# A change to a kernel

A Trainium2 kernel in Tile. Each change is traced through the code before it is run; then its result is given, and at the end why.

## The inputs

From the reference program:

~~~python
D_MODEL = 1024
BATCH = 1
SEQ = 256
DEPTH = 2
CHUNK = 64
HEAD_DIM = 64
D_POOL = D_MODEL // 4
POOL_WINDOWS = (2, 4, 8, 16)
N_POOL_GROUPS = len(POOL_WINDOWS)
POOL_GROUP = D_POOL // N_POOL_GROUPS
D_CHUNK = 3 * D_MODEL // 8
N_CHUNK_HEADS = D_CHUNK // HEAD_DIM
LEFT_CHUNKS = 8
BAND = (LEFT_CHUNKS + 1) * CHUNK
REL_CLIP = 128
D_SB = D_MODEL - D_POOL - D_CHUNK
N_SB_HEADS = D_SB // HEAD_DIM
SB_BLOCK = 128
D_IN = D_POOL + 3 * D_CHUNK + 3 * D_SB
D_FF = ((8 * D_MODEL // 3 + 127) // 128) * 128
N_EXPERTS = 8
TOP_K = 2
D_FF_EXPERT = D_FF
N_DENSE = (DEPTH + 1) // 2
N_MOE = DEPTH // 2
ALPHA = (2.0 * DEPTH) ** 0.25
BETA = (8.0 * DEPTH) ** -0.25
LN_EPS = 1e-5
RMS_EPS = 1e-6
NEG_INF = -1e30
GRID_W = 64
BLOCK = 128
NA_HEADS = 8
NA_ROW_K = 8
NA_COL_K = 16
SW_Q_HEADS = 8
SW_KV_HEADS = 2
SW_WINDOW = 128
DIFF_HEADS = 4
N_BRANCH = 3
BRANCH_W = 512
D_FF_2 = 2816
ROPE_THETA = 10000.0
EPS = 1e-6
NEG = -1e30
A_W = NA_HEADS * HEAD_DIM
B_QW = SW_Q_HEADS * HEAD_DIM
def setup_inputs(seed=0):
    out = dict(first_inputs(seed))
    for name, value in second_inputs(seed + 1).items():
        if name != "x":
            out[name + "_2"] = value
    return out
def setup_inputs(seed=0):
    import zlib
    import numpy as np
    out = dict(_drawn_inputs(seed))
    spreads = {}
    factors = {'pool_scale': 3.155, 'sw_sink_2': 8.0, 'diff_lambda_k1_2': 4.998, 'ffn2_post_g_2': 2.706}
    for name, (base, spread) in spreads.items():
        noise = np.random.default_rng([zlib.crc32(name.encode()), seed]).standard_normal(out[name].shape)
        drawn = base * np.exp(spread * noise) if base else spread * noise
        out[name] = __import__('jax').numpy.asarray(drawn.astype(out[name].dtype))
    for name, factor in factors.items():
        out[name] = (out[name] * factor).astype(out[name].dtype)
    return out
~~~

## The kernel

This version passes the check below. Parts that the changes do not touch are left out, as marked.

~~~python
import math
from contextlib import ExitStack
import numpy as np
import concourse.bass as bass
import concourse.tile as tile
from concourse import bass_utils, mybir
F32 = mybir.dt.float32
F32R = mybir.dt.float32r
BF16 = mybir.dt.bfloat16
I32 = mybir.dt.int32
AF = mybir.ActivationFunctionType
ALU = mybir.AluOpType
AX = mybir.AxisListType
PSUM = bass.MemoryType.PSUM
P = 128
D = 1024
S = 256
FF = 2816
NT = S // P
NK = D // P
NCH = FF // 256
NE = 8
DEPTH = 2
ALPHA = (2.0 * DEPTH) ** 0.25
# ... lines 25 to 27 left out
SLAB = 2048
POOL_WINDOWS = (2, 4, 8, 16)
def plan_columns(name, l, cols):
    return [("cols", name, l, tuple(cols), kq) for kq in range(2)]
def plan_rows(name, idx, n, base=0):
    return [("rows", name, idx, base + 256 * j) for j in range(n)]
def plan_ffn(names, idx):
    out = []
    def up(c):
        return [("up", names, idx, c, kq) for kq in range(2)]
    def down(c):
        return plan_rows(names[-1], idx, 1, 256 * c)
    out += up(0) + up(1)
    for c in range(2, NCH):
        out += down(c - 2) + up(c)
    out += down(NCH - 2) + down(NCH - 1)
# ... lines 44 to 54 left out
def stream_plan():
    plan = []
    for l in range(DEPTH):
        for ch in B1_CHUNKS:
            plan += plan_columns("w_in", l, ch)
        for j in range(4):
            plan.append(("rowpair", "w_out", l, B1_OUT_ROWS[2 * j], B1_OUT_ROWS[2 * j + 1]))
        if l % 2 == 0:
            plan += plan_ffn(("ffn_wg", "ffn_wu", "ffn_wd"), (l // 2,))
        else:
            for e in range(NE):
                plan += plan_ffn(("moe_wg", "moe_wu", "moe_wd"), (l // 2, e))
    for l in range(DEPTH):
        plan += plan_ffn(("ffn1_w_gu_2", "ffn1_w_down_2"), (l,))
        for c in range(3):
            plan += plan_columns("w_in_2", l, [(A0 + 512 * c, A0 + 512 * c + 512)])
        plan += plan_columns("w_in_2", l, [(B0, B0 + 512)])
        plan.append(("half", "w_in_2", l, B0 + 512))
# ... lines 73 to 82 stand in the diff
def lay_slab(item, inp, out):
    kind = item[0]
    if kind == "cols":
        _, name, l, cols, kq = item
        o = out.reshape(P, 4, 512)
        w = inp[name][l][512 * kq : 512 * kq + 512].reshape(4, P, -1)
        at = 0
        for a, b in cols:
            o[:, :, at : at + b - a] = w[:, :, a:b].transpose(1, 0, 2)
            at += b - a
    elif kind == "half":
        _, name, l, a = item
        w = inp[name][l][:, a : a + 256].reshape(8, P, 256)
        out.reshape(P, 8, 256)[:] = w.transpose(1, 0, 2)
    elif kind == "quad":
        _, name, idx, a = item
        w = inp[name][idx][:, a : a + 512].reshape(4, P, 512)
        out.reshape(P, 4, 512)[:] = w.transpose(1, 0, 2)
    elif kind == "up":
        _, names, idx, c, kq = item
# ... lines 103 to 109 left out
        r = slice(512 * kq, 512 * kq + 512)
        o[:, :, :256] = g[r].reshape(4, P, 256).transpose(1, 0, 2)
        o[:, :, 256:] = u[r].reshape(4, P, 256).transpose(1, 0, 2)
    elif kind == "rows":
        _, name, idx, r = item
        w = inp[name][idx][r : r + 256].reshape(2, P, 1024)
        out.reshape(P, 2, 1024)[:] = w.transpose(1, 0, 2)
    else:
        _, name, l, r0, r1 = item
        o = out.reshape(P, 2, 1024)
        o[:, 0] = inp[name][l][r0 : r0 + P]
# ... lines 121 to 127 stand in the diff
    f = np.float32
    c = np.zeros((P, CW), f)
    i = np.arange(P)
    c[:, C_IDENT : C_IDENT + P] = np.eye(P, dtype=f)
    c[:, C_IOTA : C_IOTA + P] = i[None, :]
    c[:, C_NTRI : C_NTRI + P] = -(i[:, None] >= i[None, :]).astype(f)
# ... lines 134 to 140 stand in the diff
    cos, sin = np.cos(ang.astype(np.float64)), np.sin(ang.astype(np.float64))
    sin[:, :32] *= -1.0
    for t in range(NT):
        r = slice(t * P, t * P + P)
        c[:, C_COS + 64 * t : C_COS + 64 * t + 64] = cos[r].astype(f)
        c[:, C_SIN + 64 * t : C_SIN + 64 * t + 64] = sin[r].astype(f)
    m = np.zeros((P, MW), f)
    for o in (0, 256):
        m[:, M_SB + o : M_SB + o + P] = np.where(i[:, None] < i[None, :], 0.0, -BIG)
        m[:, M_CH + o : M_CH + o + P] = np.where(i[None, :] // 64 <= i[:, None] // 64, 0.0, -BIG)
    col = i % 64
    j = np.arange(512) % 64
    start = np.clip(col - 8, 0, 48)
    ok = (j[None, :] >= start[:, None]) & (j[None, :] < start[:, None] + 16)
    m[:, M_A : M_A + 512] = np.where(ok, 0.0, -BIG)
    k = np.arange(256)
    for t in range(NT):
        ok = np.abs(i[:, None] + P * t - k[None, :]) <= 128
        m[:, M_B + 256 * t : M_B + 256 * t + 256] = np.where(ok, 0.0, -BIG)
    pool = np.zeros((P, 4, 384), f)
    tt = np.arange(S)
    for g, w in enumerate(POOL_WINDOWS):
        mt = np.zeros((S, S))
# ... lines 164 to 171 left out
class Vectors:
    def __init__(self):
        self.at, self.n = {}, 0
    def add(self, key, size):
        self.at[key] = self.n
# ... lines 177 to 190 left out
REL_W = 384
RPB_W = 128
class Program:
# ... lines 194 to 202 left out
        self.ps = pool("ps", 1, space=PSUM)
        self.gp = pool("gains", 4)
        self.sp = pool("small", 3)
        self.next_raw = self.next_split = self.freed = 0
        self.raw, self.slabs = {}, {}
        self.bg, self.begun, self.credit, self.every, self.width = [], set(), 0, 12, 2
        self.uid = 0
        self.setup()
    def nm(self, s):
        self.uid += 1
        return f"{s}_{self.uid}"
    def psum(self, tag, bufs, shape=(P, 512), dt=F32):
        return self.ps.tile(list(shape), dt, tag=tag, name=self.nm(tag), bufs=bufs)
    def mmp(self):
        return self.psum("mm", 2)
    def trp(self):
        return self.psum("tr", 2)
    def accp(self):
        return self.psum("acc", 4)
    def small(self, w, tag=None):
        if tag:
            return self.tp.tile([P, w], F32, tag=tag, name=self.nm("s"), bufs=1)
        return self.sp.tile([P, w], F32, tag=f"s{w}", name=self.nm("s"), bufs=8)
    def more(self, upto_split):
        nc = self.nc
        n = len(PLAN)
        while self.next_split < min(n, upto_split):
            i = self.next_split
            self.load(i + self.RAW)
            raw = self.raw.pop(i)
            hi = self.wp.tile([P, SLAB], F32R, tag="hi", name=f"hi_{i}")
            lo = self.wp.tile([P, SLAB], F32R, tag="lo", name=f"lo_{i}")
# ... lines 235 to 240 left out
    def load(self, upto):
        while self.next_raw < min(len(PLAN), upto):
            i = self.next_raw
            raw = self.rawp.tile([P, SLAB], F32, tag="raw", name=f"raw_{i}")
# ... lines 245 to 255 left out
    def free(self, upto):
        for i in range(self.freed, upto):
            self.slabs.pop(i)
        self.freed = upto
        self.more(upto + self.RING)
# ... lines 261 to 280 left out
    def finish(self, gens):
        while any(g in self.bg for g in gens):
            self.step()
    def setup(self):
        nc, cp = self.nc, self.cp
        self.ident = cp.tile([P, P], F32, name="ident")
        nc.scalar.dma_start(out=self.ident, in_=self.a["consts"][:, C_IDENT : C_IDENT + P])
        self.x = [cp.tile([P, D], F32, name=f"x{t}") for t in range(NT)]
# ... lines 289 to 294 left out
        self.xTh = cp.tile([P, NK, S], F32R, name="xTh")
        self.xTl = cp.tile([P, NK, S], F32R, name="xTl")
        self.xh = [self.xTh[:, :, t * P : t * P + P] for t in range(NT)]
        self.xl = [self.xTl[:, :, t * P : t * P + P] for t in range(NT)]
        self.iota = self.cst(C_IOTA, P)
        self.ones = self.cst(C_ONE, 1)
        cb = cp.tile([P, MW + 2 * P], BF16, name="constsb")
        for h in range(2):
            m = self.wide("masks")
            s = slice(h * (MW // 2), (h + 1) * (MW // 2))
            nc.sync.dma_start(out=m[:, : MW // 2], in_=self.a["masks"][:, s])
            nc.vector.tensor_copy(cb[:, s], m[:, : MW // 2])
        nc.vector.tensor_copy(cb[:, MW : MW + P], self.ident)
        nc.vector.tensor_copy(cb[:, MW + P :], self.cst(C_TRI, P))
        self.identb, self.trib = cb[:, MW : MW + P], cb[:, MW + P :]
        self.mask = {k: cb[:, o : o + w] for k, o, w in (("s", M_SB, 384), ("c", M_CH, 384), ("a", M_A, 512), ("b", M_B, 512))}
        self.negones = cp.tile([P, P], F32, name="negones")
        nc.gpsimd.memset(self.negones, -1.0)
        self.onesb = cp.tile([P, P], BF16, name="onesb")
        nc.gpsimd.memset(self.onesb, 1.0)
        self.junk = cp.tile([P, 512], BF16, name="junk")
        self.mhalf = cp.tile([P, 16], F32, name="mhalf")
        nc.gpsimd.memset(self.mhalf, -0.5)
    def wide(self, name):
        return self.gp.tile([P, D], F32, tag="g", name=self.nm(name))
    def cst(self, at, n):
        return self.c[:, at - P : at - P + n]
    def gain(self, key, l, off=0, n=D):
        t = self.wide("g")
        self.bcast(t[:, :n], key, l, off, n)
        return t
    def bcast(self, out, key, l, off, n):
        v = self.a["vecs"]
        src = bass.AP(tensor=v.tensor, offset=self.vec.at[(key, l)] + off, ap=[[0, P], [1, n]])
        self.nc.gpsimd.dma_start(out=out, in_=src)
    def mm3(self, out, xh, xl, wh, wl, start, stop):
        mm = self.nc.tensor.matmul
        mm(out, lhsT=xh, rhs=wh, start=start, stop=False)
        mm(out, lhsT=xh, rhs=wl, start=False, stop=False)
        mm(out, lhsT=xl, rhs=wh, start=False, stop=stop)
    def project(self, out, xh, xl, slabs, width=512):
        per = SLAB // width
        k = 0
        n = per * len(slabs)
        for s in slabs:
            hi, lo = self.slabs[s]
            for j in range(per):
                c = slice(j * width, j * width + width)
                self.mm3(out, xh[:, k, :], xl[:, k, :], hi[:, c], lo[:, c], k == 0, k == n - 1)
                k += 1
                self.tick(3 * width / 512)
# ... lines 346 to 359 stand in the diff
        nc = self.nc
        x = self.x[t]
        st = self.small(12)
        for h in range(2):
            nc.vector.bn_stats(st[:, 6 * h : 6 * h + 6], x[:, 512 * h : 512 * h + 512])
        mv = self.small(2)
        nc.vector.bn_aggr(mv, st.rearrange("p (a b) -> p a b", a=2))
        ve = self.small(1)
        nc.vector.tensor_scalar(ve, mv[:, 1:2], LN_EPS, None, ALU.add)
        r = self.small(1)
        self.rpow(r, ve)
        for h in range(2):
            s = slice(512 * h, 512 * h + 512)
            nc.vector.scalar_tensor_tensor(x[:, s], x[:, s], mv[:, 0:1], g[:, s], ALU.subtract, ALU.mult)
        for h in range(2):
            s = slice(512 * h, 512 * h + 512)
            nc.vector.scalar_tensor_tensor(x[:, s], x[:, s], r, b[:, s], ALU.mult, ALU.add)
    def rms_scale(self, ss, n, eps, mul=1.0):
        w = ss.shape[-1]
        e = self.small(w)
        m = 1.0 / (mul * mul)
        self.nc.vector.tensor_scalar(e, ss, m / n, m * eps, ALU.mult, ALU.add)
# ... lines 382 to 384 left out
    def row_scale(self, halves):
# ... lines 386 to 388 left out
        self.nc.vector.tensor_scalar(e, ss[:, 0:1], ss[:, 1:2], D * RMS_EPS, ALU.add, ALU.add)
        self.rpow(r, e)
        return r
    def rms_pre(self, t, g):
        u = self.wide("u")
        cut = [slice(512 * h, 512 * h + 512) for h in range(2)]
        r = self.row_scale(lambda h: self.x[t][:, cut[h]])
        for s in cut:
            self.nc.vector.scalar_tensor_tensor(u[:, s], self.x[t][:, s], 32.0, g[:, s], ALU.mult, ALU.mult)
        for s in cut:
            self.nc.vector.tensor_scalar(u[:, s], u[:, s], r, None, ALU.mult)
        self.transpose_x(t, u, self.xh[t], self.xl[t])
# ... lines 401 to 410 left out
        ps = self.mmp()
        self.project(ps, xh, xl, slabs)
        return self.glu(ps, hh, hl)
    def glu(self, ps, hh, hl):
# ... lines 415 to 418 left out
        def turn():
            tr = self.trp()
# ... lines 421 to 424 left out
    def down_unit(self, banks, hh, hl, slab, first, last):
        hi, lo = self.slabs[slab]
# ... lines 427 to 430 left out
    def ffn(self, toks, xh, xl, names, idx, done, mid=None):
        acc, H, turns = {}, {}, []
        def up(c, t, s):
            H[c, t] = [self.tp.tile([P, 2, P], F32R, tag=f"h{v}", name=self.nm("h"), bufs=3 * len(toks)) for v in "hl"]
            turn = self.up_unit(xh[t], xl[t], s, *H[c, t])
            settle()
            turns.append(turn)
# ... lines 438 to 440 left out
        def down(c, t, s):
            if t not in acc:
                acc[t] = [self.accp() for _ in range(2)]
            self.down_unit(acc[t], *H.pop((c, t)), s, c == 0, c == NCH - 1)
            settle()
        def take_up(c):
            return [i for kq in range(2) for i in self.take(1, ("up", names, idx, c, kq))]
# ... lines 448 to 450 left out
        for t in toks:
            up(0, t, u0)
            up(1, t, u1)
        self.free(u1[-1] + 1)
        for c in range(2, NCH - 1):
            d = take_down(c - 2)
            for t in toks:
                down(c - 2, t, d)
            self.free(d + 1)
            u = take_up(c)
            for t in toks:
                up(c, t, u)
            self.free(u[-1] + 1)
            if mid:
                mid(c)
        c = NCH - 1
        d = take_down(c - 2)
        for t in toks:
            down(c - 2, t, d)
# ... lines 470 to 484 stand in the diff
        self.free(d2 + 1)
    def to_features(self, dst, src, n, scale=1.0):
        ps = self.trp()
        for k in range(n):
            self.nc.tensor.transpose(ps[:, k * P : k * P + P], src[:, k * P : k * P + P], self.ident)
        self.nc.scalar.mul(dst, ps[:, : n * P].rearrange("p (k t) -> p k t", k=n), scale)
    def hybrid(self, l):
        nc, tc = self.nc, self.tc
        mm = nc.tensor.matmul
        with tc.tile_pool(name=f"hyb{l}", bufs=1) as tp:
            self.tp = tp
            t_ = lambda w, tag, dt=F32, bufs=1: tp.tile([P] + list(w), dt, tag=tag, name=self.nm(tag), bufs=bufs)
# ... lines 497 to 500 left out
            src = bass.AP(tensor=self.a["rel"].tensor, offset=l * 6 * REL_W, ap=[[1, P], [REL_W, 6], [1, 256]])
            q.dma_start(out=rel, in_=src)
            poolm = []
            for j in range(2):
                g = self.wide("poolm")
                q.dma_start(out=g[:, :768], in_=self.a["poolm"][:, 768 * j : 768 * j + 768])
                poolm.append(g[:, :768].rearrange("p (g t) -> p g t", g=2))
# ... lines 508 to 512 left out
            up = t_([NT, 256], "upool")
# ... lines 514 to 548 left out
            def finish(g, j, o, col, pre=None):
                if j == 0:
                    sq[g] = self.wide("sq").rearrange("p (j t) -> p j t", j=4)
                if pre is None:
                    nc.scalar.activation(sq[g][:, j, :], o, AF.Square)
                    s = col
                else:
                    nc.scalar.activation(sq[g][:, j, :], o, AF.Square, scale=pre)
                    s = self.small(1)
                    nc.vector.tensor_tensor(s, col, pre, ALU.mult)
                nc.scalar.activation(yh[g][:, j, :], o, AF.Identity, scale=s)
                nc.vector.scalar_tensor_tensor(
                    yl[g][:, j, :], o, s, yh[g][:, j, :].bitcast(F32), ALU.mult, ALU.subtract
                )
# ... lines 563 to 607 left out
            def chunk(j):
                both = []
                part = (slice(0, P), slice(P, 384))
                for i, h in enumerate((2 * j, 2 * j + 1)):
# ... lines 612 to 618 left out
                    mx, sm, rs = self.small(2), self.small(2), self.small(2)
# ... lines 620 to 635 left out
                for s in both:
                    yield
                    tr = self.trp()
# ... lines 639 to 670 left out
            s0, s1 = chunk_slabs(0), chunk_slabs(1)
# ... lines 672 to 689 left out
            def out(g, k, n, t, r):
                tt = slice(t * P, t * P + P)
                for h in range(2):
                    ps = self.mmp()
                    for j in range(n):
                        hi, lo = self.slabs[ws[(k + j) // 2]]
# ... lines 696 to 700 left out
            scale = {}
# ... lines 702 to 717 left out
    def mixer(self, l):
        nc, tc = self.nc, self.tc
        mm = nc.tensor.matmul
        with tc.tile_pool(name=f"mix{l}", bufs=1) as tp:
            self.tp = tp
            t_ = lambda w, tag, dt=F32, bufs=1: tp.tile([P] + list(w), dt, tag=tag, name=self.nm(tag), bufs=bufs)
            def rpb_bias(h):
                b = t_([6, 64], "rpb", bufs=3)
                for r in range(2):
                    src = bass.AP(
# ... lines 728 to 750 left out
            def proj(t, slabs, width=512):
                ps = self.mmp()
                self.project(ps[:, :width], self.xh[t], self.xl[t], slabs, width)
                return ps
# ... lines 755 to 776 left out
            def keys_first(p):
                tr = self.trp()
# ... lines 779 to 797 left out
            def head_a(h, q, k):
# ... lines 799 to 801 left out
                mx, sm, rs = self.small(2), self.small(2), self.small(2)
# ... lines 803 to 815 left out
            def head_b(h, q, k):
# ... lines 817 to 819 left out
                mx, sm, rs, es = self.small(2), self.small(2), self.small(2), self.small(2)
# ... lines 821 to 844 left out
            def head_c(h, q, k, v, o):
                pm, rs = [], self.small(4)
# ... lines 847 to 889 left out
                tr = self.trp()
# ... lines 891 to 894 left out
            s0, s1 = slabs2(A0), slabs2(A0 + 512)
# ... lines 896 to 899 left out
            s0 = slabs2(A0 + 1024)
            for t in range(NT):
                nc.scalar.copy(v[:, t, :], proj(t, s0))
            self.free(s0[-1] + 1)
# ... lines 904 to 906 left out
            s0 = slabs2(B0)
            s1 = self.take(1, ("half", "w_in_2", l))
            for t in range(NT):
                rope_feats(q, proj(t, s0), t, 0.125)
            for t in range(NT):
                ps = proj(t, s1, 256)
                w = t_([512], "pj", bufs=2)
# ... lines 914 to 918 left out
                nc.scalar.copy(v[:, t, :], ps[:, P:256])
            self.free(s1[-1] + 1)
            ob = oT()
            wb = self.beside([pair(head_b, j, q, k, v, lambda h: 64 * (h // 4), ob) for j in range(4)])
            self.finish(wa)
            q, k, v = qkv()
            for c, d, scale in ((0, q, 0.125), (1, k, 1.0), (2, None, None)):
                s0 = slabs2(C0 + 512 * c)
                for t in range(NT):
                    ps = proj(t, s0)
                    if d is None:
                        nc.scalar.copy(v[:, t, :], ps)
                    else:
                        rope_feats(d, ps, t, scale)
# ... lines 933 to 952 stand in the diff
                        for k in range(4):
                            w = slice(k * 512, k * 512 + 512)
                            self.mm3(ps, o[0][:, k, tt], o[1][:, k, tt], hi[:, w], lo[:, w], k == 0, k == 3)
                            self.tick(3)
                        g, d = gt[t], merged[t][:, f]
                        if n == 0:
                            nc.vector.scalar_tensor_tensor(d, g, 1.0, ps, ALU.add, ALU.mult)
# ... lines 960 to 976 stand in the diff
                for h in range(2):
                    for k in range(NK):
                        hi, lo = self.slabs[ws[k // 2]]
                        w = slice((k % 2) * 1024 + h * 512, (k % 2) * 1024 + h * 512 + 512)
                        self.mm3(
                            banks[h], self.xh[t][:, k, :], self.xl[t][:, k, :], hi[:, w], lo[:, w], k == 0, k == NK - 1
                        )
                self.rms_post(t, banks, gpost, 1.0)
                self.rms_pre(t, gpre)
            self.free(ws[-1] + 1)
    def dense(self, l):
        nc = self.nc
        g, b = self.gain("ln2_g", l), self.gain("ln2_b", l)
        def done(t, banks):
            for h in range(2):
                xs = self.x[t][:, 512 * h : 512 * h + 512]
                nc.vector.scalar_tensor_tensor(xs, xs, ALPHA, banks[h], ALU.mult, ALU.add)
            self.layer_norm(t, g, b)
            self.transpose_x(t, self.x[t], self.xh[t], self.xl[t])
        with self.tc.tile_pool(name=f"ffn{l}", bufs=1) as self.tp:
            self.ffn(range(NT), self.xh, self.xl, ("ffn_wg", "ffn_wu", "ffn_wd"), (l // 2,), done)
    def route(self, l, tp):
        nc = self.nc
        mm = nc.tensor.matmul
# ... lines 1001 to 1016 stand in the diff
        other, own = lg.unsqueeze(2).to_broadcast(sh), lg.unsqueeze(3).to_broadcast(sh)
        gt, eq = t_([NT, NE, NE], "gt"), t_([NT, NE, NE], "eq")
# ... lines 1019 to 1029 stand in the diff
        for i in range(2):
            nc.vector.tensor_scalar(m[i], rank, float(i), None, ALU.is_equal)
            nc.vector.tensor_tensor(tmp, lg, m[i], ALU.mult)
            nc.vector.tensor_reduce(v[i], tmp, AX.X, ALU.add)
        e, w = t_([NT], "e"), t_([NT], "w")
        nc.vector.tensor_tensor(e, v[1], v[0], ALU.subtract)
        nc.scalar.activation(e, e, AF.Exp)
# ... lines 1037 to 1069 stand in the diff
            with tc.For_i(0, NE, 1) as e:
                own = self.small(NE, tag="own")
                nc.vector.tensor_scalar(own, self.iota[:, :NE], cur, None, ALU.is_equal)
                nc.vector.tensor_scalar(cur, cur, 1.0, None, ALU.add)
                pos, gt = self.small(NT, tag="pos"), self.small(NT, tag="gt")
                for dst, src in ((pos, posm), (gt, gate)):
                    tmp = self.small(NT * NE, tag="tmp")
                    for t in range(NT):
                        nc.vector.tensor_tensor(tmp[:, NE * t : NE * t + NE], src[:, t], own, ALU.mult)
                    nc.vector.tensor_reduce(dst, tmp.rearrange("p (t e) -> p t e", t=NT), AX.X, ALU.add)
                nc.vector.tensor_scalar(pos, pos, -float(P), None, ALU.add)
                pm = self.tp.tile([P, NT, S], F32R, tag="pm", name=self.nm("pm"), bufs=1)
                for t in range(NT):
                    nc.vector.tensor_scalar(pm[:, t, :P], self.iota, pos[:, t : t + 1], None, ALU.is_equal)
                st = self.tp.tile([P, 2, S], F32R, tag="st", name=self.nm("st"), bufs=2)
                tr = self.trp()
                for t in range(NT):
                    nc.tensor.transpose(tr[:, t * P : t * P + P], pm[:, t, :P].bitcast(F32), self.ident)
                nc.scalar.copy(st[:, 0], tr[:, :S])
                xe = big("xel", [2, NK, P], F32R)
                for k in range(NK):
                    for i, src in enumerate((xth, xtl)):
                        ps = self.trp()
# ... lines 1093 to 1118 stand in the diff
        for h in range(2):
            f = slice(512 * h, 512 * h + 512)
            self.split(yh[:, f], yl[:, f], banks[h])
        for t in range(NT):
            for h in range(2):
                f = slice(512 * h, 512 * h + 512)
                ps = self.mmp()
                c = slice(t * P, t * P + P)
                mm(ps, lhsT=s[:, c], rhs=yh[:, f], start=True, stop=False)
# ... lines 1128 to 1165 stand in the diff
                    for i, src in enumerate((xth, xtl)):
                        for t in range(NT):
                            mm(
                                ps[:, i * S : i * S + S],
                                lhsT=src[t][:, k * P : k * P + P],
                                rhs=pm[:, t, :],
                                start=t == 0,
                                stop=t == NT - 1,
                            )
# ... lines 1175 to 1189 stand in the diff
                    g = gather(pr + 1)
                    nxt = next(g)
                    expert(2 * pr + 1, *cur, lambda c: next(g, None))
                    for _ in g:
# ... lines 1194 to 1203 stand in the diff
        def done(t, banks):
            self.rms_post(t, banks, gpost, 0.5)
            if gpre is not None:
                self.rms_pre(t, gpre)
            else:
                self.nc.sync.dma_start(out=self.a["out"][0, t * P : t * P + P, :], in_=self.x[t])
        with self.tc.tile_pool(name=f"{which}_{l}", bufs=1) as self.tp:
            self.ffn(range(NT), self.xh, self.xl, (f"{which}_w_gu_2", f"{which}_w_down_2"), (l,), done)
    def run(self):
# ... lines 1213 to 1216 left out
            if self.stop == step:
                for t in range(NT):
                    self.nc.sync.dma_start(out=self.a["out"][0, t * P : t * P + P, :], in_=self.x[t])
                return True
            return False
        for t in range(NT):
            self.transpose_x(t, self.x[t], self.xh[t], self.xl[t])
        for l in range(DEPTH):
# ... lines 1225 to 1236 stand in the diff
                return
            self.mixer(l)
            if over():
                return
            self.half_ffn(l, "ffn2", ("ffn1_pre_g_2", l + 1) if l + 1 < DEPTH else None)
            if l + 1 < DEPTH and over():
                return
        assert self.taken == len(PLAN)
def host_arrays(inp):
    f = np.float32
    a = {}
    w = np.empty((len(PLAN), P, SLAB), f)
    for i, item in enumerate(PLAN):
        lay_slab(item, inp, w[i])
    a["w"] = w
    a["x"] = np.ascontiguousarray(inp["x"][0])
    a["consts"], a["masks"], a["poolm"] = shape_constants()
    v = vector_map()
    flat = np.zeros((1, v.n), f)
    for (k, l), o in v.at.items():
        d = np.ravel(inp[k][l])
        flat[0, o : o + d.size] = d
    a["vecs"] = flat
    cols = np.zeros((DEPTH, P, 10), f)
    for l in range(DEPTH):
        for j, r in enumerate(B1_OUT_ROWS):
# ... lines 1263 to 1266 left out
    pw = np.zeros((DEPTH, P, 2, P), f)
# ... lines 1268 to 1271 left out
    at = np.minimum(np.arange(REL_W) - 127, 128) + 128
# ... lines 1273 to 1293 left out
~~~

## The check

Each version is built for the chip and then run in the instruction-level simulator with its race detector on. The run must end, and the outputs must be finite and agree with the reference within bounds. A version can fail by a data race, a semaphore race, a deadlock, NaN or inf, wrong values, a read of memory that it has not written, or a refusal by the build. The simulator fills memory that was never written with NaN and refuses most reads of bytes that still belong to an earlier tile. Tile gives a tile its slot at its first write; tiles of one tag take their slots in the order in which the code first writes them, while other ready work may be reordered; a deadlock over slots is found when the kernel is built.

## Change 1, to the kernel above

~~~diff
--- before.py
+++ after.py
@@ -73,10 +73,14 @@
         for c in range(3):
             plan += plan_columns("w_in_2", l, [(C0 + 512 * c, C0 + 512 * c + 512)])
         for n in range(3):
+            gates, values = [], []
             for c in range(2):
                 g = G0 + 1024 * n + 512 * c
-                plan += plan_columns("w_in_2", l, [(g, g + 512)])
-                plan.append(("quad", "w_branch_2", (l, n), 512 * c))
+                gates.append(plan_columns("w_in_2", l, [(g, g + 512)]))
+                values.append([("quad", "w_branch_2", (l, n), 512 * c)])
+            order = (0, 0, 1, 1) if n < 2 else (0, 1, 0, 1)
+            for i, c in enumerate(order):
+                plan += (gates if (i % 2 == 0 if n < 2 else i < 2) else values)[c]
         plan += plan_rows("w_out_2", (l,), 4)
         plan += plan_ffn(("ffn2_w_gu_2", "ffn2_w_down_2"), (l,))
     return plan
@@ -121,7 +125,7 @@
         o[:, 1] = inp[name][l][r1 : r1 + P]
 PLAN = stream_plan()
 MOE_FIRST = next(i for i, it in enumerate(PLAN) if it[0] == "up" and it[1][0] == "moe_wg")
-C_IDENT, C_IOTA, C_NTRI, C_TRI, C_LOW, C_ONE = 0, 128, 256, 384, 512, 576
+C_IDENT, C_IOTA, C_NTRI, C_TRI, C_LOW, C_ONE, C_SUM = 0, 128, 256, 384, 512, 576, 584
 C_COS, C_SIN, CW = 592, 720, 848
 M_SB, M_CH, M_A, M_B, MW = 0, 384, 768, 1280, 1792
 def shape_constants():
@@ -134,7 +138,8 @@
     c[:, C_TRI : C_TRI + P] = (i[:, None] < i[None, :]).astype(f)
     low = (np.arange(8)[None, :] < np.arange(8)[:, None]).astype(f)
     c[:, C_LOW : C_LOW + 64] = low.reshape(1, 64)
-    c[:, C_ONE : C_ONE + 16] = 1.0
+    c[:, C_ONE] = 1.0
+    c[:16, C_SUM : C_SUM + 8] = np.tile(np.eye(8, dtype=f), (2, 1))
     inv = f(10000.0) ** (-np.arange(0, 64, 2, dtype=f) / f(64))
     ang = np.arange(S, dtype=f)[:, None] * inv[None, :].astype(f)
     ang = np.concatenate([ang, ang], axis=-1)
@@ -346,14 +351,21 @@
     def split(self, hi, lo, src):
         self.nc.scalar.copy(hi, src)
         self.nc.vector.tensor_tensor(lo, src, hi.bitcast(F32), ALU.subtract)
+    def transpose_half(self, t, h, src, hi, lo, scale=None):
+        ps = self.trp()
+        for k in range(4):
+            f = 4 * h + k
+            self.nc.tensor.transpose(ps[:, k * P : k * P + P], src[:, f * P : f * P + P], self.ident)
+        v = ps.rearrange("p (k t) -> p k t", k=4)
+        hi, lo = hi[:, 4 * h : 4 * h + 4, :], lo[:, 4 * h : 4 * h + 4, :]
+        if scale is None:
+            self.split(hi, lo, v)
+        else:
+            self.nc.scalar.mul(hi, v, scale)
+            self.nc.vector.scalar_tensor_tensor(lo, v, scale, hi.bitcast(F32), ALU.mult, ALU.subtract)
     def transpose_x(self, t, src, hi, lo):
         for h in range(2):
-            ps = self.trp()
-            for k in range(4):
-                f = 4 * h + k
-                self.nc.tensor.transpose(ps[:, k * P : k * P + P], src[:, f * P : f * P + P], self.ident)
-            v = ps.rearrange("p (k t) -> p k t", k=4)
-            self.split(hi[:, 4 * h : 4 * h + 4, :], lo[:, 4 * h : 4 * h + 4, :], v)
+            self.transpose_half(t, h, src, hi, lo)
     def rpow(self, out, src):
         self.nc.gpsimd.tensor_tensor(out, src, self.mhalf[:, : src.shape[-1]], ALU.pow)
     def layer_norm(self, t, g, b):
@@ -470,15 +482,10 @@
         self.free(d + 1)
         u = take_up(c)
         d1, d2 = take_down(c - 1), take_down(c)
-        t0, rest = toks[0], toks[1:]
-        up(c, t0, u)
-        down(c - 1, t0, d1)
-        for t in rest:
+        for t in toks:
             up(c, t, u)
-        down(c, t0, d2)
-        done(t0, acc[t0])
-        self.free(u[-1] + 1)
-        for t in rest:
+            if t == toks[-1]:
+                self.free(u[-1] + 1)
             down(c - 1, t, d1)
             down(c, t, d2)
             done(t, acc[t])
@@ -933,20 +940,21 @@
                 self.free(s0[-1] + 1)
             self.finish(wb)
             merged = [t_([4, S], n, bufs=2).rearrange("p k t -> p (k t)") for n in "qk"]
-            def branch(n, o, wait=()):
+            def branch(n, o):
                 bg = self.gain("b_gate_2", l, n * D)
-                for c in range(2):
+                def gates(c, tags):
                     s0 = slabs2(G0 + 1024 * n + 512 * c)
+                    gt = [t_([512], tag, bufs=b) for tag, b in tags]
+                    for t in range(NT):
+                        ps = proj(t, s0)
+                        nc.vector.tensor_tensor(gt[t], ps, bg[:, 512 * c : 512 * c + 512], ALU.add)
+                        nc.scalar.activation(gt[t], gt[t], AF.Tanh, scale=0.5)
+                    self.free(s0[-1] + 1)
+                    return gt
+                def values(c, gt):
                     sb = self.take(1, ("quad", "w_branch_2", (l, n), 512 * c))[0]
                     f = slice(512 * c, 512 * c + 512)
-                    gt = [t_([512], f"gt{t}") for t in range(NT)]
-                    for t in range(NT):
-                        ps = proj(t, s0)
-                        nc.vector.tensor_tensor(gt[t], ps, bg[:, f], ALU.add)
-                        nc.scalar.activation(gt[t], gt[t], AF.Tanh, scale=0.5)
-                    self.free(s0[-1] + 1)
                     hi, lo = self.slabs[sb]
-                    self.finish(wait)
                     for t in range(NT):
                         ps = self.mmp()
                         tt = slice(t * P, t * P + P)
@@ -960,17 +968,25 @@
                         else:
                             nc.vector.scalar_tensor_tensor(g, g, 1.0, ps, ALU.add, ALU.mult)
                             nc.vector.tensor_tensor(d, d, g, ALU.add)
+                        if n == 2:
+                            self.transpose_half(t, c, merged[t], self.xh[t], self.xl[t], 0.5)
                     self.free(sb + 1)
+                own = [("gt0", 1), ("gt1", 1)]
+                if n < 2:
+                    for c in range(2):
+                        values(c, gates(c, own))
+                else:
+                    gt = [gates(0, [("pj", 2)] * 2), gates(1, own)]
+                    self.finish(wc)
+                    for c in range(2):
+                        values(c, gt[c])
             branch(0, oa)
             oc = oT()
             wc = self.beside([head_c(h, q, k, v, oc) for h in range(4)])
             branch(1, ob)
-            branch(2, oc, wc)
+            branch(2, oc)
             gpost = self.gain("mix_post_g_2", l)
             gpre = self.gain("ffn2_pre_g_2", l)
-            for t in range(NT):
-                nc.vector.tensor_scalar(merged[t], merged[t], 0.5, None, ALU.mult)
-                self.transpose_x(t, merged[t], self.xh[t], self.xl[t])
             ws = [self.take(1, ("rows", "w_out_2", (l,), 256 * j))[0] for j in range(4)]
             for t in range(NT):
                 banks = [self.accp() for _ in range(2)]
@@ -1001,16 +1017,18 @@
         t_ = lambda w, tag, dt=F32: tp.tile([P] + list(w), dt, tag=tag, name=self.nm(tag), bufs=1)
         rt = t_([NK, NE], "rt")
         nc.gpsimd.dma_start(out=rt, in_=self.a["router"][l // 2])
-        rh, rl = t_([NK, NE], "rh", F32R), t_([NK, NE], "rl", F32R)
-        self.split(rh, rl, rt)
+        rs = t_([NK, 2 * NE], "rs", F32R)
+        self.split(rs[:, :, :NE], rs[:, :, NE:], rt)
         ps = self.trp()
         for k in range(NK):
-            self.mm3(ps[:NE, :S], rh[:, k, :], rl[:, k, :], self.xTh[:, k, :], self.xTl[:, k, :], k == 0, k == NK - 1)
-        lt = tp.tile([NE, S], F32, tag="lt", name=self.nm("lt"), bufs=1)
-        nc.vector.tensor_copy(lt, ps[:NE, :S])
+            mm(ps[: 2 * NE, :S], lhsT=rs[:, k, :], rhs=self.xTh[:, k, :], start=k == 0, stop=False)
+            mm(ps[: 2 * NE, :S], lhsT=rs[:, k, :], rhs=self.xTl[:, k, :], start=False, stop=k == NK - 1)
+        lt = tp.tile([2 * NE, S], F32, tag="lt", name=self.nm("lt"), bufs=1)
+        nc.vector.tensor_copy(lt, ps[: 2 * NE, :S])
         ps = self.trp()
         for t in range(NT):
-            nc.tensor.transpose(ps[:, NE * t : NE * t + NE], lt[:, t * P : t * P + P], self.ident[:NE, :NE])
+            c = slice(NE * t, NE * t + NE)
+            mm(ps[:, c], lhsT=lt[:, t * P : t * P + P], rhs=self.cst(C_SUM, NE)[: 2 * NE], start=True, stop=True)
         lg = t_([NT, NE], "lg")
         nc.vector.tensor_copy(lg, ps[:, : NT * NE].rearrange("p (t e) -> p t e", t=NT))
         sh = [P, NT, NE, NE]
@@ -1019,11 +1037,23 @@
         low = self.cst(C_LOW, 64).rearrange("p (a b) -> p a b", a=NE)
         nc.vector.tensor_tensor(gt, other, own, ALU.is_gt)
         nc.vector.tensor_tensor(eq, other, own, ALU.is_equal)
-        for t in range(NT):
-            nc.vector.tensor_tensor(eq[:, t], eq[:, t], low, ALU.mult)
+        nc.vector.tensor_tensor(eq, eq, low.unsqueeze(1).to_broadcast(sh), ALU.mult)
         nc.vector.tensor_tensor(gt, gt, eq, ALU.add)
         rank = t_([NT, NE], "rank")
         nc.vector.tensor_reduce(rank, gt, AX.X, ALU.add)
+        sel = t_([NT, NE], "sel")
+        selb = t_([NT, NE], "selb", BF16)
+        nc.vector.tensor_scalar(selb, rank, 1.5, None, ALU.is_lt)
+        nc.vector.tensor_scalar(sel, rank, 1.5, None, ALU.is_lt)
+        ps = self.trp()
+        mm(ps[:, 0:NE], lhsT=self.trib, rhs=selb[:, 0], start=True, stop=True)
+        mm(ps[:, NE : 2 * NE], lhsT=self.trib, rhs=selb[:, 1], start=True, stop=False)
+        mm(ps[:, NE : 2 * NE], lhsT=self.onesb, rhs=selb[:, 0], start=False, stop=True)
+        pos = ps[:, : 2 * NE].rearrange("p (t e) -> p t e", t=NT)
+        posm = t_([NT, NE], "posm")
+        nc.vector.scalar_tensor_tensor(posm, pos, 1.0, sel, ALU.add, ALU.mult)
+        nc.vector.tensor_scalar(posm, posm, -1.0, None, ALU.add)
+        yield posm
         m = [t_([NT, NE], f"m{i}") for i in range(2)]
         v = [t_([NT], f"v{i}") for i in range(2)]
         tmp = t_([NT, NE], "tmp")
@@ -1037,33 +1067,22 @@
         nc.vector.tensor_scalar(w, e, 1.0, None, ALU.add)
         nc.vector.reciprocal(w, w)
         nc.vector.tensor_tensor(e, e, w, ALU.mult)
-        gate, posm = t_([NT, NE], "gate"), t_([NT, NE], "posm")
+        gate = t_([NT, NE], "gate")
         bw = lambda a: a.unsqueeze(2).to_broadcast([P, NT, NE])
         nc.vector.tensor_tensor(gate, m[0], bw(w), ALU.mult)
         nc.vector.tensor_tensor(tmp, m[1], bw(e), ALU.mult)
         nc.vector.tensor_tensor(gate, gate, tmp, ALU.add)
-        sel = t_([NT, NE], "sel")
-        selb = t_([NT, NE], "selb", BF16)
-        nc.vector.tensor_tensor(sel, m[0], m[1], ALU.add)
-        nc.vector.tensor_copy(selb, sel)
-        ps = self.trp()
-        mm(ps[:, 0:NE], lhsT=self.trib, rhs=selb[:, 0], start=True, stop=True)
-        mm(ps[:, NE : 2 * NE], lhsT=self.trib, rhs=selb[:, 1], start=True, stop=False)
-        mm(ps[:, NE : 2 * NE], lhsT=self.onesb, rhs=selb[:, 0], start=False, stop=True)
-        pos = ps[:, : 2 * NE].rearrange("p (t e) -> p t e", t=NT)
-        nc.vector.scalar_tensor_tensor(posm, pos, 1.0, sel, ALU.add, ALU.mult)
-        nc.vector.tensor_scalar(posm, posm, -1.0, None, ALU.add)
         ps = self.trp()
         for t in range(NT):
             mm(ps[:, :NE], lhsT=self.onesb, rhs=selb[:, t], start=t == 0, stop=t == NT - 1)
         most, count = t_([1], "most"), t_([1], "count", I32)
         nc.vector.tensor_reduce(most, ps[:, :NE], AX.X, ALU.max)
         nc.vector.tensor_copy(count, most)
-        return gate, posm, count
+        yield gate, count
     def crowded(self, gate, posm, count, xth, xtl):
         nc, tc = self.nc, self.tc
         mm = nc.tensor.matmul
-        big = lambda tag, shape, dt: self.tp.tile([P] + shape, dt, tag=tag, name=self.nm(tag), bufs=2)
+        big = lambda tag, shape, dt: self.tp.tile([P] + shape, dt, tag=tag, name=self.nm(tag), bufs=1)
         with tc.If(nc.values_load(count[0:1, 0:1], min_val=0, max_val=S) > P):
             cur = self.small(1, tag="cur")
             nc.vector.memset(cur, 0.0)
@@ -1093,26 +1112,26 @@
                         for t in range(NT):
                             mm(ps[:, :P], lhsT=src[t][:, k * P : k * P + P], rhs=pm[:, t, :P], start=t == 0, stop=t == NT - 1)
                         nc.scalar.copy(xe[:, i, k, :], ps[:, :P])
+                hi, lo = [a.rearrange("p k t -> p (k t)") for a in (self.xTh, self.xTl)]
                 def slab(j):
                     raw = big("xeh", [SLAB], F32)
                     nc.sync.dma_start(out=raw, in_=self.a["w"][bass.ds(e * (3 * NCH) + (MOE_FIRST + j), 1)].squeeze(0))
-                    hi, lo = big("xeh", [SLAB], F32R), big("xel", [SLAB], F32R)
                     self.split(hi, lo, raw)
-                    return hi, lo
                 acc = [self.accp() for _ in range(2)]
                 for c in range(NCH):
                     ps = self.mmp()
                     for kq in range(2):
-                        hi, lo = slab(2 * c + kq if c < 2 else 3 * c - 1 + kq)
+                        slab(2 * c + kq if c < 2 else 3 * c - 1 + kq)
                         for j in range(4):
                             k, w = 4 * kq + j, slice(512 * j, 512 * j + 512)
                             self.mm3(ps, xe[:, 0, k, :], xe[:, 1, k, :], hi[:, w], lo[:, w], k == 0, k == NK - 1)
                     h = [self.tp.tile([P, 2, P], F32R, tag=f"h{v}", name=self.nm("h"), bufs=3) for v in "hl"]
                     self.glu(ps, *h)()
-                    self.slabs["more"] = slab(3 * c + 4 if c < NCH - 1 else 3 * NCH - 1)
+                    slab(3 * c + 4 if c < NCH - 1 else 3 * NCH - 1)
+                    self.slabs["more"] = hi, lo
                     self.down_unit(acc, *h, "more", c == 0, c == NCH - 1)
                 self.scatter(acc, st[:, 0], gt)
-    def scatter(self, banks, s, gate):
+    def scatter(self, banks, s, gate, after=None):
         nc = self.nc
         mm = nc.tensor.matmul
         yh, yl = [self.tp.tile([P, D], F32R, tag=f"y{v}", name=self.nm("y"), bufs=1) for v in "hl"]
@@ -1128,38 +1147,29 @@
                 mm(ps, lhsT=s[:, c], rhs=yl[:, f], start=False, stop=True)
                 xs = self.x[t][:, f]
                 nc.vector.scalar_tensor_tensor(xs, ps, gate[:, t : t + 1], xs, ALU.mult, ALU.add)
-    def moe(self, l):
+            if after:
+                after(t)
+    def moe(self, l, pre=None):
         nc, tc = self.nc, self.tc
         mm = nc.tensor.matmul
         names = ("moe_wg", "moe_wu", "moe_wd")
         with tc.tile_pool(name=f"moe{l}", bufs=1) as tp:
             self.tp = tp
             t_ = lambda w, tag, dt=F32, bufs=1: tp.tile([P] + list(w), dt, tag=tag, name=self.nm(tag), bufs=bufs)
-            gate, posm, count = self.route(l, tp)
-            whole = lambda a: a.rearrange("p k t -> p (k t)")
-            xth = [whole(self.xTh)[:, t * D : t * D + D] for t in range(NT)]
-            xtl = [whole(self.xTl)[:, t * D : t * D + D] for t in range(NT)]
-            for t in range(NT):
-                self.split(xth[t], xtl[t], self.x[t])
-            for t in range(NT):
-                nc.vector.tensor_scalar(self.x[t], self.x[t], ALPHA, None, ALU.mult)
-            self.crowded(gate, posm, count, xth, xtl)
+            xth = [t_([D], f"xth{t}", F32R) for t in range(NT)]
+            xtl = [t_([D], f"xtl{t}", F32R) for t in range(NT)]
+            self.split(xth[0], xtl[0], self.x[0])
+            routing = self.route(l, tp)
+            posm = next(routing)
+            self.split(xth[1], xtl[1], self.x[1])
             def gather(pr):
                 pm = t_([NT, S], "pm", F32R)
-                for t in range(NT):
-                    for i in range(2):
-                        e = 2 * pr + i
-                        nc.vector.tensor_scalar(
-                            pm[:, t, i * P : i * P + P], self.iota, posm[:, t, e : e + 1], None, ALU.is_equal
-                        )
+                iota = self.iota.unsqueeze(1).to_broadcast([P, 2, P])
+                for t in range(NT):
+                    own = posm[:, t, 2 * pr : 2 * pr + 2].unsqueeze(2).to_broadcast([P, 2, P])
+                    nc.vector.tensor_tensor(pm[:, t, :].rearrange("p (i s) -> p i s", i=2), iota, own, ALU.is_equal)
+                xe = [self.xTh, self.xTl] if pr % 2 else [t_([NK, S], f"xe{v}", F32R) for v in "hl"]
                 st = t_([2, S], "st", F32R, bufs=2)
-                tr = self.trp()
-                for i in range(2):
-                    for t in range(NT):
-                        c = i * S + t * P
-                        nc.tensor.transpose(tr[:, c : c + P], pm[:, t, i * P : i * P + P].bitcast(F32), self.ident)
-                nc.scalar.copy(st, tr.rearrange("p (i q) -> p i q", i=2))
-                xe = [t_([NK, S], f"xe{v}", F32R, bufs=2) for v in "hl"]
                 yield st, xe
                 for k in range(NK):
                     ps = self.trp()
@@ -1175,15 +1185,29 @@
                     nc.scalar.copy(xe[0][:, k, :], ps[:, :S])
                     nc.vector.tensor_copy(xe[1][:, k, :], ps[:, S:])
                     yield
-            def expert(e, st, xe, mid):
-                i = e % 2
-                c = slice(i * P, i * P + P)
-                done = lambda _, banks: self.scatter(banks, st[:, i], gate[:, :, e])
-                self.ffn([0], [xe[0][:, :, c]], [xe[1][:, :, c]], names, (l // 2, e), done, mid)
+                tr = self.trp()
+                for i in range(2):
+                    for t in range(NT):
+                        c = i * S + t * P
+                        nc.tensor.transpose(tr[:, c : c + P], pm[:, t, i * P : i * P + P].bitcast(F32), self.ident)
+                nc.scalar.copy(st, tr.rearrange("p (i q) -> p i q", i=2))
             g = gather(0)
             cur = next(g)
             for _ in g:
                 pass
+            gate, count = next(routing)
+            for t in range(NT):
+                nc.scalar.mul(self.x[t], self.x[t], ALPHA)
+            self.crowded(gate, posm, count, xth, xtl)
+            def expert(e, st, xe, mid, after=None):
+                i = e % 2
+                c = slice(i * P, i * P + P)
+                done = lambda _, banks: self.scatter(banks, st[:, i], gate[:, :, e], after)
+                self.ffn([0], [xe[0][:, :, c]], [xe[1][:, :, c]], names, (l // 2, e), done, mid)
+            def norms(t):
+                self.layer_norm(t, gg, gb)
+                if pre is not None:
+                    self.rms_pre(t, gp)
             for pr in range(NE // 2):
                 expert(2 * pr, *cur, None)
                 if pr + 1 < NE // 2:
@@ -1194,10 +1218,9 @@
                         pass
                     cur = nxt
                 else:
-                    expert(2 * pr + 1, *cur, None)
-            gg, gb = self.gain("ln2_g", l), self.gain("ln2_b", l)
-            for t in range(NT):
-                self.layer_norm(t, gg, gb)
+                    gg, gb = self.gain("ln2_g", l), self.gain("ln2_b", l)
+                    gp = self.gain(*pre) if pre else None
+                    expert(2 * pr + 1, *cur, None, norms)
     def half_ffn(self, l, which, next_pre):
         gpost = self.gain(f"{which}_post_g_2", l)
         gpre = self.gain(*next_pre) if next_pre else None
@@ -1225,12 +1248,9 @@
             self.hybrid(l)
             if over():
                 return
-            self.dense(l) if l % 2 == 0 else self.moe(l)
+            self.dense(l) if l % 2 == 0 else self.moe(l, ("ffn1_pre_g_2", 0))
             if over():
                 return
-        g = self.gain("ffn1_pre_g_2", 0)
-        for t in range(NT):
-            self.rms_pre(t, g)
         for l in range(DEPTH):
             self.half_ffn(l, "ffn1", ("mix_pre_g_2", l))
             if over():
~~~

### Trace

1. The hunks in order.
 - `stream_plan`: slab order of gates and values per `n`.
 - Constants: `C_SUM` = 584, `C_ONE` narrowed to one column.
 - `transpose_half`: tag `tr`, optional scale.
 - `ffn` tail: order of `up`/`down`/`free`.
 - `branch`: gates and values separate, tag `pj` borrowed, `xh`/`xl` written early.
 - `route`: `rs`, a 16-row `lt`, a summing matmul; it becomes a generator that yields `posm` and then `gate, count`.
 - `crowded`: tags `xeh`/`xel` go from `bufs=2` to `bufs=1`, and `hi, lo` become `xTh`/`xTl`.
 - `scatter`: an `after` hook.
 - `moe`: `xth`/`xtl` become own tiles, `gather(0)` moves before `crowded`, odd pairs use `xTh`/`xTl`, norms move into the last scatter.
 - `run`: the loop of `rms_pre` goes.

2. Slab order. For n<2, `order` is (0,0,1,1) and even i picks gates: gates 0, values 0, gates 1, values 1. The code calls `values(c, gates(c, own))`, the same sequence. For n=2 the order (0,1,0,1) with i<2 as gates gives gates 0, gates 1, values 0, values 1, which is how `gates(0,…)`, `gates(1,…)`, then `values` take them. Slabs match.

3. Constants. `C_LOW` fills 512..575, `C_ONE` is 576, `C_SUM` is 584..591, `C_COS` starts at 592. `self.ones = self.cst(C_ONE, 1)` reads one column. The 16×8 write is two stacked identities. No overlap.

4. Does `transpose_half` overwrite features still needed? In branch 2 both `gates` calls project from `self.xh` before any `values`. Half c reads columns 512c..512c+511 of `merged[t]`, which `nc.vector.tensor_tensor(d, d, g, ALU.add)` has just finished. The factor 0.5 is applied to `hi`, and `lo` is 0.5·v − hi, so the removed scaling is replaced. `lo` takes one PSUM tensor input; `hi` is in SBUF, which the Trainium skill's PSUM page permits for VectorE. Closed.

5. Could `pj` tiles block the background? Two `pj` tiles are held over `self.finish(wc)`. Whether `head_c` uses `pj` lies in left-out lines, so nothing rests on it.

6. `ffn` tail with toks (0,1), c = 10. `up(10,0)` appends its turn; `down(9,0)` ends in `settle()`, so the turn precedes `down(10,0)`. Token 1 repeats it, and `free(u[-1] + 1)` comes only after its `up`. With toks [0] the free follows the single `up`. `d1`, `d2` come after `u` in the plan, so they stay. Closed, as far as the unseen `settle` body allows.

7. `route`. `rs` is [128, 8, 16]; both halves are written by `split`. Each matmul gives 16 rows by 256 columns, and the `C_SUM` matmul adds row e and row 8+e: 16 contraction rows, 128 outputs, 8 columns. Both t use `start=True` on disjoint columns of a bank, and neither accumulates later. `rank < 1.5` picks ranks 0 and 1, equal to the old `m[0]+m[1]`. `sel` and `selb` are written before the matmuls. `low.unsqueeze(1).to_broadcast(sh)` has the shape of `eq`. Values are sound.

8. `gather(0)`. It writes `pm` with `iota` compared to `posm`, legal fp32 operands in SBUF. `pr % 2` is 0, so `xe = [t_([NK, S], f"xe{v}", F32R) for v in "hl"]` makes tiles of tags `xeh` and `xel`, `bufs=1` by the default of `t_`. The loop `for _ in g: pass` runs all eight k, so `nc.scalar.copy(xe[0][:, k, :], ps[:, :S])` and `nc.vector.tensor_copy(xe[1][:, k, :], ps[:, S:])` are written before `crowded`. Each tag's only slot is now taken.

9. When does that slot come back? `cur = next(g)` holds `(st, xe)`. The readers are `expert(0, *cur, None)` and `expert(1, *cur, …)`, whose `ffn` multiplies by `xe[0][:, :, c]` and `xe[1][:, :, c]` for c = 0..10. Both stand after `self.crowded(gate, posm, count, xth, xtl)` in the code.

10. Does `crowded` share those slots? `big` is `self.tp.tile([P] + shape, dt, tag=tag, …, bufs=1)`, and `self.tp = tp` was set in `moe`, so pool and tag are the same. `xe = big("xel", [2, NK, P], F32R)` is 2·8·128·4 = 8192 bytes a partition, the same as `gather`'s 8·256·4, and `raw = big("xeh", [SLAB], F32)` is also 8192. Its first write, `nc.scalar.copy(xe[:, i, k, :], ps[:, :P])`, needs the single `xel` slot; the load into `raw` needs the single `xeh` slot. Both are held by the tiles of step 8. The branch being untaken at run time does not help: its tiles are allocated when the kernel is built.

11. Could the scheduler run experts 0 and 1 ahead of the `If`, releasing the slots? Their `up` writes go into tiles from `self.mmp()`, tag `mm`, 2 buffers, and `crowded` also takes `mm` tiles, earlier in the code. Tiles of one tag are first written in code order, so expert 0's first `mm` tile follows those in the `If`. Its `acc` tiles likewise follow `acc = [self.accp() for _ in range(2)]`. The `If` body is also scheduled as one unit. So `crowded` waits for expert 0 and 1 to read `xe`, and expert 0 waits for `crowded`. The cycle closes on every schedule.

12. Was this cycle open in the kernel before? There `crowded` ran before `gather(0)`, so its `xeh`/`xel` tiles had their last access before `gather`'s tiles were first written. The move of `gather(0)` creates the overlap, and one slot per tag leaves no room for it.

13. Remaining places. `crowded` writing `xTh`/`xTl` as `hi, lo` comes after the router matmuls, and `xth`/`xtl` are now separate tiles. `gather(1)` writes `xTh` only after expert 0. `norms` writes `xTh` through `rms_pre` after experts 6 and 7 have read it, a tracked dependency. The `pm` tile of `gather(0)` has its last reads in the transposes before `crowded`, and `st` has two slots, so neither blocks. `nc.scalar.mul` by `ALPHA` follows both splits of `self.x`.

14. Weighing: routing, slab order and branch arithmetic hold. The circular wait over the single `xel` slot (and `xeh` behind it) does not depend on data or schedule and is met during the build, before any value exists. The forecast is a deadlock over slots.

Verdict before the run: it deadlocks (chance of passing: 5 in 100).

### Result

The version deadlocked.

~~~text
DeadlockException: Deadlock detected!
Tile hi_65_4523 (needed by I-4525, InstTensorCopy from kernel.py::242) is waiting for a slot of tag 'hi' of pool 'wts' (bufs=4); all of that tag's slots are held by hi_61_3478, hi_62_3486, hi_63_3494, hi_64_3502.
Tile raw_69_4529 (needed by I-4530, InstDMACopy from kernel.py::250) is waiting for a slot of tag 'raw' of pool 'raw' (bufs=4); all of that tag's slots are held by raw_65_3484, raw_66_3492, raw_67_3500, raw_68_4521.
Tile xel_517_3718 (needed by I-3681, BassTileConditionalBlock from kernel.py::1086) is waiting for a slot of tag 'xel' of pool 'moe1' (bufs=1); all of that tag's slots are held by xel_486_3572.
If the tiles on a line above must be live at the same time, raise bufs= for their tag or give some of them another tag.
  line 1311, in kernel: build(nc, arrays)
  line 1304, in build: with tile.TileContext(nc) as tc, ExitStack() as ctx:
~~~

## Trying a fix

Steps 8 to 11 found this: `xel_517_3718` is the `xe` of `crowded`, and `xel_486_3572` is the tile from `gather(0)`. The `hi` and `raw` lines are slab queues stalled behind it. `gather(0)` must fill its pair after `crowded`, which costs no SBUF.

~~~diff
--- before.py
+++ after.py
@@ -1192,12 +1192,12 @@
                         nc.tensor.transpose(tr[:, c : c + P], pm[:, t, i * P : i * P + P].bitcast(F32), self.ident)
                 nc.scalar.copy(st, tr.rearrange("p (i q) -> p i q", i=2))
+            gate, count = next(routing)
+            for t in range(NT):
+                nc.scalar.mul(self.x[t], self.x[t], ALPHA)
+            self.crowded(gate, posm, count, xth, xtl)
             g = gather(0)
             cur = next(g)
             for _ in g:
                 pass
-            gate, count = next(routing)
-            for t in range(NT):
-                nc.scalar.mul(self.x[t], self.x[t], ALPHA)
-            self.crowded(gate, posm, count, xth, xtl)
             def expert(e, st, xe, mid, after=None):
                 i = e % 2
~~~

The `xe` and `raw` tiles of `crowded` end before `gather(0)` first writes `xel` and `xeh`, so one slot per tag serves both. `gather(0)` still reads the separate `xth` and `xtl`, which `crowded` leaves intact. No tile is added. The remaining risk is a hidden fault: three gains plus `u` fill the four slots of tag `g` in `norms`, and two `pj` tiles stay live over `self.finish(wc)`, where unprinted lines may need them. Chance of passing: 82 in 100.

The patched version passed the check.

The run confirms that with `gather(0)` after `crowded` the build orders every tile and the outputs pass; the patched version was not run on a chip. It does not prove any hunk alone. The patch cures the fault but gives up the early gather: `posm` is still yielded first, yet no gather now stands between the two yields. Tags of their own for `xe` and `raw` should keep it, if 16384 more bytes a partition fit; that was not tried.

## Why change 1 failed

A tile holds its slot until its last reader, so a one-slot tag cannot serve a second tile that must be written before that reader. The rule comes from the message and from Tile's slot behaviour. Before the change, `crowded` stood ahead of `gather(0)`, so its tiles ended before the gathered ones were first written, and both uses had `bufs=2`.

On a chip. The build stops while the instructions are being ordered, so no program exists and nothing reaches a chip.

The trace in hindsight. Steps 8 to 11 decided it, and they hold. The message confirms `xel`; `xeh` is not among its lines, though the printed code gives that tag the same conflict. Step 11's ordering of the `mm` and `acc` tiles agrees with the build's report but is not itself printed in it. Steps 5 and 6 rested on left-out lines (`head_c`, `settle`). The patched version keeps the branch split, the `pj` tags, the `ffn` tail, the router and the norms hook, so its build and simulator run cover those doubts; whether the `If` body was executed there is not shown.

To carry over. When a producer stands ahead of a block that shares its pool tag, check whether the tile's last readers stand after the block, and whether the tag has slots enough for that tile and the block's own tiles; a conditional body's tiles count at build time even if its branch is not taken.
